# A change to a kernel

A Trainium2 kernel in Tile. Each change is traced through the code before it is run; then its result is given, and at the end why.

## The inputs

From the reference program:

~~~python
D_MODEL = 1024
BATCH = 1
SEQ = 512
DEPTH = 1
CHUNK = 64
HEAD_DIM = 64
N_HEADS_A = 8
N_HEADS_B = 8
WIDTH_A = N_HEADS_A * HEAD_DIM
WIDTH_B = N_HEADS_B * HEAD_DIM
LEFT_CHUNKS = 8
BAND = (LEFT_CHUNKS + 1) * CHUNK
MAX_REL = 128
N_REL = 2 * MAX_REL + 1
SB_BLOCK = 128
N_EXPERTS = 16
N_GROUPS = 4
EXPERTS_PER_GROUP = N_EXPERTS // N_GROUPS
TOP_K = 2
D_EXPERT = 512
ALPHA = (2 * DEPTH) ** 0.25
BETA_INIT = (8 * DEPTH) ** -0.25
LN_EPS = 1e-5
SPLIT_A = 3 * WIDTH_A
SPLIT_B = SPLIT_A + 3 * WIDTH_B
PROJ_COLS = SPLIT_B + 2 * D_MODEL
kernel_name = "hybrid_chunked_relpos_stickbreaking_grouped_moe_deepnorm"
_drawn_inputs = setup_inputs
def setup_inputs(seed: int = 0) -> dict:
    key = jax.random.key(seed)
    ks = jax.random.split(key, 16)
    f32 = jnp.float32
    col_scale = np.ones((PROJ_COLS,), np.float32)
    col_scale[2 * WIDTH_A:3 * WIDTH_A] = BETA_INIT
    col_scale[SPLIT_A + 2 * WIDTH_B:SPLIT_B] = BETA_INIT
    x = jax.random.normal(ks[0], (BATCH, SEQ, D_MODEL), f32)
    w_in = jax.random.normal(ks[1], (DEPTH, D_MODEL, PROJ_COLS), f32) * D_MODEL ** -0.5 * jnp.asarray(col_scale)
    rel_bias = jax.random.normal(ks[2], (DEPTH, N_HEADS_A, N_REL), f32) * 0.1
    w_up_a = jax.random.normal(ks[3], (DEPTH, WIDTH_A, D_MODEL), f32) * WIDTH_A ** -0.5 * BETA_INIT
    w_up_b = jax.random.normal(ks[4], (DEPTH, WIDTH_B, D_MODEL), f32) * WIDTH_B ** -0.5 * BETA_INIT
    w_out = jax.random.normal(ks[5], (DEPTH, D_MODEL, D_MODEL), f32) * D_MODEL ** -0.5 * BETA_INIT
    ln1_g = 1.0 + 0.02 * jax.random.normal(ks[6], (DEPTH, D_MODEL), f32)
    ln1_b = 0.02 * jax.random.normal(ks[7], (DEPTH, D_MODEL), f32)
    w_router = jax.random.normal(ks[8], (D_MODEL, N_EXPERTS), f32) * D_MODEL ** -0.5
    b_router = 0.01 * jax.random.normal(ks[9], (N_EXPERTS,), f32)
    w_gate = jax.random.normal(ks[10], (DEPTH, N_EXPERTS, D_MODEL, D_EXPERT), f32) * D_MODEL ** -0.5 * BETA_INIT
    w_up = jax.random.normal(ks[11], (DEPTH, N_EXPERTS, D_MODEL, D_EXPERT), f32) * D_MODEL ** -0.5 * BETA_INIT
    w_down = jax.random.normal(ks[12], (DEPTH, N_EXPERTS, D_EXPERT, D_MODEL), f32) * D_EXPERT ** -0.5 * BETA_INIT
    ln2_g = 1.0 + 0.02 * jax.random.normal(ks[13], (DEPTH, D_MODEL), f32)
    ln2_b = 0.02 * jax.random.normal(ks[14], (DEPTH, D_MODEL), f32)
    return {"x": x, "w_in": w_in, "rel_bias": rel_bias, "w_up_a": w_up_a, "w_up_b": w_up_b,
            "w_out": w_out, "ln1_g": ln1_g, "ln1_b": ln1_b, "w_router": w_router,
            "b_router": b_router, "w_gate": w_gate, "w_up": w_up, "w_down": w_down,
            "ln2_g": ln2_g, "ln2_b": ln2_b}
def setup_inputs(seed=0):
    import zlib
    import numpy as np
    out = dict(_drawn_inputs(seed))
    spreads = {}
    factors = {'rel_bias': 8.0, 'w_up_a': 4.006, 'b_router': 16.346, 'ln2_g': 7.529, 'ln2_b': 7.885}
    for name, (base, spread) in spreads.items():
        noise = np.random.default_rng([zlib.crc32(name.encode()), seed]).standard_normal(out[name].shape)
        drawn = base * np.exp(spread * noise) if base else spread * noise
        out[name] = __import__('jax').numpy.asarray(drawn.astype(out[name].dtype))
    for name, factor in factors.items():
        out[name] = (out[name] * factor).astype(out[name].dtype)
    return out
~~~

## The kernel

This version passes the check below. Parts that the changes do not touch are left out, as marked.

~~~python
from contextlib import ExitStack
import concourse.bass as bass
import concourse.tile as tile
from concourse import mybir
from concourse._compat import with_exitstack
F32 = mybir.dt.float32
F32R = mybir.dt.float32r
BF = mybir.dt.bfloat16
I32 = mybir.dt.int32
AF = mybir.ActivationFunctionType
OP = mybir.AluOpType
AX = mybir.AxisListType
P = 128
S = 512
D = 1024
KT = D // P
NT = S // P
HD = 64
NE = 16
DE = 512
CAP = 128
NS = 3
NR = NE - NS
# ... lines 24 to 29 stand in the diff
SCALE = HD ** -0.5
NEG = -1.0e30
BIG = 16384
TINY = 2.0 ** -126
NG = 8
NRAW = 24
GB = 1
NRAW3 = 11
AHEAD = 4
LOADC = 2, 0
GENERAL = 12, 3
SPX = 1
PLAIN0 = 4
RAW1 = 2
EARLY = 2
RING = 4
NXG = 2
LASTP = 180
WARM = 8
WARM3 = 4
WARM4 = 2
NWO1 = 2
@with_exitstack
def kernel_body(ctx: ExitStack, tc: tile.TileContext, xT, x, wq, wv, relr, wupa, wupb, wout,
                      ln1g, ln1b, wrt, brt, gbc, wg, wu, wd, ln2g, ln2b, out):
    nc = tc.nc
    PSUM = bass.MemoryType.PSUM
    def sb(name, bufs=1, side="left"):
        return tc.tile_pool(name=name, bufs=bufs, side=side, reuse_waits="tile")
    def ps(name):
        return tc.tile_pool(name=name, bufs=1, space=PSUM, reuse_waits="tile")
    const = ctx.enter_context(sb("const"))
    ring = ctx.enter_context(sb("ring"))
    dram = ctx.enter_context(tc.tile_pool(name="dram", bufs=1, space=bass.MemoryType.DRAM))
    ctx.enter_context(nc.allow_non_contiguous_dma(reason="row layouts"))
    x1d = dram.tile([S, D], F32, name="x1d")
    x1k = dram.tile([S, D], F32, name="x1k")
    jp = const.tile([P, P], I32, name="jp")
    nc.gpsimd.iota(jp, pattern=[[1, P]], base=0, channel_multiplier=-1)
    ident = const.tile([P, P], F32, name="ident")
    nc.vector.tensor_scalar(ident, jp, 0.0, None, op0=OP.is_equal)
    identb = const.tile([P, P], BF, name="identb")
    nc.vector.tensor_scalar(identb, jp, 0.0, None, op0=OP.is_equal)
    tri = const.tile([P, P], BF, name="tri")
    nc.vector.tensor_scalar(tri, jp, 0.0, None, op0=OP.is_gt)
    mhalf = const.tile([P, 1], F32, name="mhalf")
    nc.gpsimd.memset(mhalf, -0.5)
    ones = const.tile([P, P], BF, name="ones")
    nc.gpsimd.memset(ones, 1.0)
    slots = const.tile([P, P], F32, name="slots")
    nc.gpsimd.iota(slots, pattern=[[1, P]], base=1, channel_multiplier=0,
                   allow_small_or_imprecise_dtypes=True)
    c4 = const.tile([P, 4], F32, name="c4")
    nc.gpsimd.iota(c4, pattern=[[-1, 4]], base=4, channel_multiplier=0, allow_small_or_imprecise_dtypes=True)
    tie = const.tile([P, 4, 4], F32, name="tie")
    nc.gpsimd.iota(tie, pattern=[[-1, 4], [1, 4]], base=0, channel_multiplier=0, allow_small_or_imprecise_dtypes=True)
    nc.vector.tensor_scalar(tie, tie, 0.0, -TINY, op0=OP.is_lt, op1=OP.mult)
    tokf = const.tile([P, NT, NE], F32, name="tokf")
    nc.gpsimd.iota(tokf, pattern=[[P, NT], [0, NE]], base=BIG, channel_multiplier=1,
                   allow_small_or_imprecise_dtypes=True)
    part = const.tile([P, 1], BF, name="part")
    nc.gpsimd.iota(part, pattern=[[0, 1]], base=0, channel_multiplier=1, allow_small_or_imprecise_dtypes=True)
    aux = const.tile([P, NT], BF, name="aux")
    nc.gpsimd.iota(aux, pattern=[[P, NT]], base=-BIG, channel_multiplier=0,
                   allow_small_or_imprecise_dtypes=True)
    ordered, pe_order = [False], [False]
    def ko(ins):
        pe = pe_order[0] and ins.ins.engine == mybir.EngineType.PE
        return tc.keep_in_program_order(ins) if ordered[0] or pe else ins
    def split_hi(raw, eng="a"):
        hi = ring.tile([P, 1024], F32R, name="whi", bufs=RING)
        lo = ring.tile([P, 1024], F32R, name="wlo", bufs=RING)
        if eng == "a":
            ko(nc.scalar.activation(hi, raw, AF.Copy))
        else:
            ko(nc.vector.tensor_copy(hi, raw))
        return raw, hi, lo
    def split_lo(raw, hi, lo, eng="v"):
        e = nc.vector if eng == "v" else nc.gpsimd
        ko(e.tensor_tensor(lo, raw, hi.bitcast(F32), op=OP.subtract))
# ... lines 110 to 112 left out
    def split_w(src):
        raw = raw1.tile([P, 1024], F32, name="raw", bufs=RAW1)
        nc.sync.dma_start(raw, src)
        return split(raw)
    def busy(o, n):
        for _ in range(n):
            ko(nc.tensor.matmul(o.rearrange("p (k f) -> p k f", k=4), ones, ones[:, None, :].to_broadcast([P, 4, P]),
                                start=True, stop=True))
    def mm3(o, ahi, alo, bhi, blo, start, stop):
        ko(nc.tensor.matmul(o, ahi, bhi, start=start, stop=False))
        ko(nc.tensor.matmul(o, ahi, blo, start=False, stop=False))
        ko(nc.tensor.matmul(o, alo, bhi, start=False, stop=stop))
# ... lines 125 to 133 left out
    at = e_at.enter_context(sb("at", side="right"))
# ... lines 135 to 139 left out
    VT = []
    OH = [opool.tile([P, 4, S], F32R, name=f"ohi{b}") for b in range(2)]
    OL = [opool.tile([P, 4, S], F32R, name=f"olo{b}") for b in range(2)]
    def load_x(c, first):
        raw = at.tile([P, 1024], F32, name="xr", bufs=2)
        if c == 0:
            w = raw1.tile([P, 1024], F32, name="raw", bufs=RAW1)
            hi = ring.tile([P, 1024], F32R, name="whi", bufs=RING)
# ... lines 148 to 165 left out
    def values(b):
        VT.append(at.tile([P, NT, 512], F32, name=f"v{b}"))
# ... lines 168 to 191 left out
    def qk_proj(b, pr):
        heads = [[], []]
        sgn = -SCALE if b == 0 else SCALE
        def q_done(pq):
            for h in range(2):
                hs = slice(h * HD, (h + 1) * HD)
                q = at.tile([P, S], F32R, name="q", bufs=4)
                nc.scalar.activation(q[0:HD], pq[hs], AF.Copy, scale=sgn)
                nc.vector.scalar_tensor_tensor(q[HD:P], pq[hs], sgn, q[0:HD].bitcast(F32),
                                               op0=OP.mult, op1=OP.subtract)
                heads[h].append(q)
# ... lines 203 to 225 left out
    class Head:
# ... lines 227 to 231 left out
        def softmax(self, i):
# ... lines 233 to 242 left out
            nc.vector.tensor_tensor_reduce(l[:, :n], s[:, :n], self.tb[:, S - n:], scale=1.0, scalar=-NEG,
                                           op0=OP.add, op1=OP.min, accum_out=st[:, 0, i:i + 1])
            p = at.tile([P, n], F32, name=f"p{i}", bufs=2 if i else 1)
            nc.scalar.activation(p[:, :n], l[:, :n], AF.Exp, bias=st[:, 0, i:i + 1], scale=-1.0,
# ... lines 247 to 249 left out
            self.p.append(p)
        def sticks(self, i):
# ... lines 252 to 254 left out
            nc.scalar.activation(kp[:, :n], s[:, :n], AF.Sigmoid, scale=-1.0)
# ... lines 256 to 263 left out
            self.p.append(p)
# ... lines 265 to 279 left out
    def gate(c, b, g, psum=None):
        def done(pg):
            if phase[0]:
                nc.scalar.activation(g, pg, AF.Sigmoid)
            else:
                nc.scalar.activation(g, pg, AF.Copy)
                logits.append(g)
# ... lines 287 to 320 left out
    for k in range(2 * len(pairs)):
# ... lines 322 to 337 left out
        heads_.append(H)
# ... lines 339 to 376 left out
    xn = [raw3.tile([P, D], F32, name=f"raw{NRAW + 8 + i}") for i in range(NT)]
    lnw = x1p.tile([P, 2, D], F32, name="lnw")
    nc.scalar.dma_start(lnw[:, 0], ln1g.to_broadcast([P, D]))
    nc.scalar.dma_start(lnw[:, 1], ln1b.to_broadcast([P, D]))
# ... lines 381 to 389 left out
    nc.gpsimd.tensor_tensor(wrb, wr, gb[:, 1, :, None].to_broadcast([P, KT, NE]), op=OP.mult)
    nc.gpsimd.tensor_tensor(wr, wr, gb[:, 0, :, None].to_broadcast([P, KT, NE]), op=OP.mult)
# ... lines 392 to 395 left out
    for k, t in enumerate((wr, wrb)):
        nc.vector.tensor_reduce(rsum[:, k], t.rearrange("p k e -> p e k"), axis=AX.X, op=OP.add)
# ... lines 398 to 438 left out
    xgb = [keep.tile([P, D], F32, name=f"xg{j}") for j in range(NXG)]
# ... lines 440 to 457 left out
    def load2(src):
        raw = big()
        nc.sync.dma_start(raw, src)
# ... lines 461 to 464 left out
    for e in range(NE + 1):
        gu = [] if e == NE else [(e, src, c) for c in range(4) for src in (wg, wu)]
# ... lines 467 to 474 left out
    def chunk(e, src, c):
        if e < NS:
            return src[e, c]
# ... lines 478 to 483 left out
        return src[bass.ds(known[e], 1), c].rearrange("o p f -> p (o f)")
# ... lines 485 to 495 left out
    def next_w(hi=False):
        n = splits.pop(0)
        used.append(n)
# ... lines 499 to 504 left out
    def next_plain():
        prefetch()
        return loaded[plain.pop(0)]
# ... lines 508 to 534 left out
    idx = keep.tile([P, NE], I32, name="idx")
    lp = mps.tile([P, 2, NT, NE], F32, name="tx")
    mvs = []
    def bc(t, n):
        return t[:, :, None].to_broadcast([P, NT, n])
# ... lines 540 to 555 left out
    def norm_stats(i):
        mv = mp.tile([P, 4], F32, name="lnmv", bufs=4)
        mvs.append(mv)
        ko(nc.vector.bn_aggr(mv[:, 0:2], stt[i].rearrange("p a b -> p (a b)")))
        ko(nc.vector.tensor_scalar(mv[:, 1:2], mv[:, 1:2], EPS, None, op0=OP.add))
        ko(nc.gpsimd.tensor_tensor(rs[:, i:i + 1], mv[:, 1:2], mhalf, op=OP.pow))
# ... lines 562 to 564 left out
    def offsets(i):
        mv = mvs[i]
        ko(nc.vector.tensor_tensor(mv[:, 2:3], mv[:, 1:2], rs[:, i:i + 1], op=OP.mult))
        ko(nc.vector.scalar_tensor_tensor(lofs[:, i], gbw[:, 1], mv[:, 2:3], lofs[:, i],
                                          op0=OP.mult, op1=OP.subtract))
    x1s = xn
    def norm(i):
        mv = mvs[i]
        ko(nc.vector.scalar_tensor_tensor(xn[i], xn[i], mv[:, 0:1], lnw[:, 0], op0=OP.subtract, op1=OP.mult))
        ko(nc.vector.scalar_tensor_tensor(xn[i], xn[i], rs[:, i:i + 1], lnw[:, 1], op0=OP.mult, op1=OP.add))
    def store(d, i, hs=slice(0, D)):
        ko(nc.sync.dma_start(d[i * P:(i + 1) * P, hs], x1s[i][:, hs]))
    pp = mps.tile([P, NT, NE], F32, name="o", bufs=4)
    def route(i):
        v = lg[:, i].rearrange("p (g e) -> p g e", g=4)
        ko(nc.vector.tensor_tensor_reduce(lg[:, i], lp[:, 1, i], lofs[:, i], scale=1.0, scalar=NEG,
# ... lines 581 to 584 left out
        ko(nc.vector.tensor_reduce(gm, v, axis=AX.X, op=OP.max))
        ko(nc.vector.tensor_tensor(d, v[:, :, None, :].to_broadcast([P, 4, 4, 4]),
                                   v[:, :, :, None].to_broadcast([P, 4, 4, 4]), op=OP.subtract))
        ko(nc.vector.scalar_tensor_tensor(en, gm, vmax[:, i:i + 1], c4, op0=OP.is_equal, op1=OP.mult))
        ko(nc.vector.tensor_tensor(c, d, tie[:, None].to_broadcast([P, 4, 4, 4]), op=OP.is_gt))
        ko(nc.vector.tensor_reduce(kk, en, axis=AX.X, op=OP.max))
        ko(nc.vector.tensor_reduce(rk, c, axis=AX.X, op=OP.add))
        ko(nc.vector.tensor_scalar(og, en, kk, None, op0=OP.is_equal))
        ko(nc.vector.scalar_tensor_tensor(mb[:, i].rearrange("p (g e) -> p g e", g=4), rk, 2.0,
                                          og[:, :, None].to_broadcast([P, 4, 4]), op0=OP.is_lt, op1=OP.mult))
# ... lines 595 to 602 left out
    def slot_onehot(e):
        oh = (ep if e == 2 else keep).tile([P, NT, P], BF, name="hl" if e == 2 else f"oh{e % 2}")
        n = HS if e >= SMALL and e not in TWICE else P
        of = slots
        if e in TWICE:
            of = ep.tile([P, 512], F32, name="gl1")[:, :P]
            nc.gpsimd.iota(of.rearrange("p (a b) -> p a b", a=2), pattern=[[0, 2], [1, HS]], base=1, channel_multiplier=0,
                           allow_small_or_imprecise_dtypes=True)
        at_e = pos[:, :, e:e + 1] if e < NS else posr[:, :, e - NS:e - NS + 1]
        ko(nc.vector.tensor_tensor(oh[:, :, :n], of[:, None, :n].to_broadcast([P, NT, n]),
                                   at_e.to_broadcast([P, NT, n]), op=OP.is_equal))
        return oh
    def onehot_first(a, b):
        ko(nc.vector.tensor_tensor(ohf[:, a:b], slots[:, None, :].to_broadcast([P, b - a, P]),
                                   pos[:, a:b, 0:1].to_broadcast([P, b - a, P]), op=OP.is_equal))
    def slot_rows(e, oh, pi):
        for i in range(NT):
            ko(nc.tensor.matmul(pi, oh[:, i], part, start=i == 0, stop=False))
            ko(nc.tensor.matmul(pi, oh[:, i], aux[:, i:i + 1], start=False, stop=i == NT - 1))
    def slot_tables(a, b, name="th"):
        pi = eps_.tile([P, b - a, 5], F32, name=name)
        m = HS if a >= SMALL and a not in TWICE else P
        for e in range(a, b):
            oh = lateoh.pop(e)
# ... lines 627 to 629 left out
        ko(nc.vector.tensor_reduce(rows[:m], pi[:m, :, 3:5], axis=AX.X, op=OP.add))
        ko(nc.vector.tensor_scalar(idx[:m, a:b], rows[:m, :, 0], float(BIG), None, op0=OP.add))
        ko(nc.vector.tensor_reduce(wsl[:m, a:b], pi[:m, :, 0:3], axis=AX.X, op=OP.add))
# ... lines 633 to 646 left out
    h0, h1 = slice(0, 512), slice(512, D)
    for i in range(NT):
# ... lines 649 to 669 left out
        if i == NT - 1:
            pre.append(next_w(hi=True))
# ... lines 672 to 689 left out
        if i:
            store(x1k, i - 1)
            store(x1d, i - 1)
    xps = [mps.tile([P, 512], F32, name="o", bufs=4) for _ in range(2)]
    picks = [(i, kt) for i in range(NT) for kt in range(KT)]
    def pick(n):
        for _ in range(n):
            i, kt = picks.pop(0)
# ... lines 698 to 709 left out
    route(3)
    positions(3, False)
    ko(nc.vector.scalar_tensor_tensor(x1s[3][:, h0], x1s[3][:, h0], rs[:, 3:4], lnw[:, 1, h0], op0=OP.mult, op1=OP.add))
    place_tokens(3)
    onehot_first(3, 4)
    ko(nc.vector.scalar_tensor_tensor(x1s[3][:, h1], x1s[3][:, h1], rs[:, 3:4], lnw[:, 1, h1], op0=OP.mult, op1=OP.add))
    for hs in (h0, h1):
        store(x1k, 3, hs)
    store(x1d, 3)
    pr = keep.tile([P, NT, NE], F32, name="pr")
    ko(nc.vector.tensor_tensor(pr, lg, bc(vmax, NE), op=OP.subtract))
    ko(nc.vector.tensor_tensor(pr, pr, bc(rs, NE), op=OP.mult))
    wet = keep.tile([P, NE, NT], F32, name="wet")
    wp = keep.tile([P, NT, NE, 5], BF, name="wp")
    nc.gpsimd.tensor_copy(wp[:, :, :, 3], part[:, None, :].to_broadcast([P, NT, NE]))
    nc.gpsimd.tensor_copy(wp[:, :, :, 4], bc(aux, NE))
    wsl = keep.tile([P, NE], F32, name="wsl")
    sm = keep.tile([P, NT, 1], F32, name="sm")
    def token_weights():
        wt = wet.rearrange("p e t -> p t e")
        for k, out in enumerate((pr, wt)):
            ko(nc.vector.tensor_reduce(sm, pr, axis=AX.X, op=OP.add))
            ko(nc.vector.reciprocal(sm, sm))
            ko(nc.vector.scalar_tensor_tensor(out, pr, (1.0, 1.0 / ALPHA)[k], sm.to_broadcast([P, NT, NE]),
                                              op0=OP.mult, op1=OP.mult))
            if k == 0:
                ko(nc.vector.tensor_tensor(pr, pr, mb, op=OP.mult))
    def weight_parts(rest, cs):
        for k in range(3):
            ko(nc.vector.tensor_copy(wp[:, :, cs, k], rest))
            if k < 2:
                ko(nc.vector.tensor_tensor(pr[:, :, cs], rest, wp[:, :, cs, k], op=OP.subtract))
                rest = pr[:, :, cs]
    pc = mps.tile([P, NE], F32, name="a", bufs=3)
    for i in range(NT):
        ko(nc.tensor.matmul(pc, ones, mb[:, i], start=i == 0, stop=i == NT - 1))
    cnt = keep.tile([P, NE], F32, name="cnt")
    cm = keep.tile([P, 1], F32, name="cm")
    bump = keep.tile([P, NE], F32, name="bump")
    nc.gpsimd.memset(bump, 0.0)
    eid = keep.tile([P, NR], I32, name="eid")
    pick(15)
    def gather(e):
        m = HS if e >= SMALL else P
        ko(nc.gpsimd.indirect_dma_start(
            out=xgb[e % NXG][:m], out_offset=None, in_=x1k,
            in_offset=bass.IndirectOffsetOnAxis(ap=idx[:m, e:e + 1], axis=0),
            bounds_check=S - 1, oob_is_err=False))
    xgt = {}
    xfirst = [place(NRAW + 8 + n, (F32R, F32)[n]).rearrange("p (k t) -> p k t", k=KT) for n in range(2)]
    for hf in range(2):
        xgt[0, hf] = [xfirst[hf][:, 4 * n:4 * n + 4] for n in range(2)]
    def split_first(hf, part):
        gh, gl = xgt[0, hf]
        t3_ = xps[hf].rearrange("p (k t) -> p k t", k=4)
        if hf == 1:
            ko(nc.scalar.activation(gh, t3_, AF.Copy))
        elif part == 0:
            ko(nc.scalar.activation(gh, t3_, AF.Copy))
        else:
            ko(nc.vector.tensor_tensor(gl, t3_, gh.bitcast(F32), op=OP.subtract))
    pre.append(next_w(hi=True))
    ko(nc.scalar.activation(pr, pr, AF.Exp))
    pre.append(next_w(hi=True))
    split_first(0, 0)
    pre.append(next_w(hi=True))
    split_first(1, 0)
    split_lo(*pre[1])
    oh1 = slot_onehot(1)
    split_lo(*pre[2])
    split_first(0, 1)
    ko(nc.vector.tensor_copy(cnt, pc))
    split_lo(*pre[3])
    e_m.close()
    ep = ctx.enter_context(sb("ep"))
    eps_ = ctx.enter_context(ps("eps"))
    xtp = {}
    NN = NR * NR
    pb = ep.tile([P, 512], F32, name="gh1")[:, :NN].rearrange("p (a b) -> p a b", a=NR)
    rank = ep.tile([P, NR], F32, name="rank")
    eidf = ep.tile([P, NR], F32, name="eidf")
    posr = ep.tile([P, NT, NR], F32, name="posr")
    wer = ep.tile([P, NT, NR], F32, name="wer")
    cu = ep.tile([P, NR], F32, name="cu")
    def square():
        return ep.tile([P, D], F32, name="y")[:, :NN].rearrange("p (a b) -> p a b", a=NR)
    def ranks():
        ko(nc.vector.scalar_tensor_tensor(cu, slots[:, :NR], -1.0 / NE, cnt[:, NS:], op0=OP.mult, op1=OP.add))
        d = square()
        ko(nc.vector.tensor_tensor(d, cu[:, None, :].to_broadcast([P, NR, NR]), cu[:, :, None].to_broadcast([P, NR, NR]),
                                   op=OP.is_ge))
        ko(nc.vector.tensor_reduce(rank, d, axis=AX.X, op=OP.add))
        ko(nc.vector.tensor_tensor(pb, rank[:, None, :].to_broadcast([P, NR, NR]),
                                   slots[:, :NR, None].to_broadcast([P, NR, NR]), op=OP.is_equal))
        d = square()
        ko(nc.vector.tensor_tensor(d, pb, slots[:, None, NS - 1:NE - 1].to_broadcast([P, NR, NR]), op=OP.mult))
        ko(nc.vector.tensor_reduce(eidf, d, axis=AX.X, op=OP.add))
        ko(nc.vector.tensor_copy(eid, eidf))
    def by_rank(out, src):
        d = ep.tile([P, D], F32, name="y")[:, :NT * NN].rearrange("p (i a b) -> p i a b", i=NT, a=NR)
        ko(nc.vector.tensor_tensor(d, src[:, :, None, NS:].to_broadcast([P, NT, NR, NR]),
                                   pb[:, None].to_broadcast([P, NT, NR, NR]), op=OP.mult))
        ko(nc.vector.tensor_reduce(out, d, axis=AX.X, op=OP.add))
    def largest():
        ko(nc.vector.tensor_scalar(bump[:, NS:], rank, SMALL - NS + 0.5, float(CAP - HS), op0=OP.is_gt, op1=OP.mult))
        ko(nc.vector.tensor_tensor_reduce(cnt, cnt, bump, scale=1.0, scalar=0.0, op0=OP.add, op1=OP.max, accum_out=cm))
    def transpose_x(e, hf):
        xg = xgb[e % NXG]
        if e >= SMALL:
            if hf == 0:
                tp = xtp[e, hf] = eps_.tile([P, KT, HS], F32, name="tx")
                for kt in range(KT):
                    ko(nc.tensor.transpose(tp[:, kt], xg[:HS, kt * P:(kt + 1) * P], ident[:HS, :HS]))
            return
        tp = xtp[e, hf] = eps_.tile([P, 512], F32, name="tx")
        for k in range(4):
            kt = 4 * hf + k
            ko(nc.tensor.transpose(tp[:, k * P:(k + 1) * P], xg[:, kt * P:(kt + 1) * P], ident))
    def split_x(e, hf):
        if e >= SMALL:
            if hf == 0:
                xt = xgt[e] = ep.tile([P, KT, HS], F32, name=f"gh{e % 2}")
                tp = xtp.pop((e, 0))
                ko(nc.scalar.activation(xt[:, :4], tp[:, :4], AF.Copy))
                ko(nc.vector.tensor_copy(xt[:, 4:], tp[:, 4:]))
            return
        gh, gl = xgt[e, hf] = [ep.tile([P, 4, P], F32R, name=f"{n}{hf}") for n in ("gh", "gl")]
        t3_ = xtp.pop((e, hf)).rearrange("p (k t) -> p k t", k=4)
        ko(nc.scalar.activation(gh, t3_, AF.Copy))
        ko(nc.vector.tensor_tensor(gl, t3_, gh.bitcast(F32), op=OP.subtract))
    def weights():
        return pre.pop(0)[-2:]
    def ahead(**kw):
        if splits and len(pre) < RING - 1:
            pre.append(next_w(**kw))
    def down(e, hh, hl):
        py = [eps_.tile([P, 512], F32, name=f"py{j}") for j in range(2)]
        def mm(c, hf, hi, lo):
            ws = slice(hf * 512, (hf + 1) * 512)
            mm3(py[hf], hh[:, c], hl[:, c], hi[:, ws], lo[:, ws], c == 0, c == 3)
        for c in range(4):
            if e + 2 < NE and c in (0, 2):
                transpose_x(e + 2, c // 2)
                if c == 0:
                    split_x(e + 2, 0)
            hi, lo = weights()
            for hf in range(2):
                mm(c, hf, hi, lo)
            ahead()
        y = ep.tile([P, D], F32, name="y")
        for hf in range(2):
            ko(nc.scalar.activation(y[:, hf * 512:(hf + 1) * 512], py[hf], AF.Copy))
        scatter(e, y)
    def scatter(e, y):
        m = HS if e >= SMALL else P
        ko(nc.gpsimd.indirect_dma_start(
            out=x1d, out_offset=bass.IndirectOffsetOnAxis(ap=idx[:m, e:e + 1], axis=0),
            in_=y[:m], in_offset=None, bounds_check=S - 1, oob_is_err=False, compute_op=OP.add))
    def down_small(e, ht):
        py = eps_.tile([P, 512], F32, name="pu", bufs=2)
        for c in range(4):
            if e + 2 < NE and c == 0:
                transpose_x(e + 2, 0)
                split_x(e + 2, 0)
            w = next_plain()
            for hf in range(2):
                ko(nc.tensor.matmul(py[hf * HS:(hf + 1) * HS], ht[:, c], w[:, hf * 512:(hf + 1) * 512],
                                    start=c == 0, stop=c == 3))
        if e >= NE - 2:
            return py
# ... lines 880 to 886 stand in the diff
            return t if shape is None else t[:, :shape[0] * shape[1]].rearrange("p (k t) -> p k t", k=shape[0])
        with tc.If(most > CAP):
            ov = at_(0)[:, :NT * NE].rearrange("p (i e) -> p i e", i=NT)
            nc.vector.tensor_tensor(ov, pos, bump[:, None].to_broadcast([P, NT, NE]), op=OP.add)
            nc.vector.tensor_scalar(ov, ov, float(CAP), -float(BIG), op0=OP.is_gt, op1=OP.mult)
            nc.vector.tensor_tensor(ov, ov, tokf, op=OP.add)
            oi = at_(1, dt=I32)[:, :NT * NE].rearrange("p (e i) -> p e i", e=NE)
            nc.vector.tensor_copy(oi.rearrange("p e t -> p t e"), ov)
            oid = dram.tile([P, NE, NT], I32, name="oid")
# ... lines 896 to 909 stand in the diff
                        for k in range(4):
                            kt = 4 * hf + k
                            nc.tensor.transpose(tp[:, k * P:(k + 1) * P], xi[:, kt * P:(kt + 1) * P], ident)
                        nc.vector.tensor_copy(gx[:, 4 * hf:4 * hf + 4], tp.rearrange("p (k t) -> p k t", k=4))
                    gu = [eps_.tile([P, DE], F32, name=f"py{j}") for j in range(2)]
                    for w, src in enumerate((wg, wu)):
                        for c in range(4):
                            wt = at_(2 + c % 2, (2, DE))
                            nc.gpsimd.dma_start(wt, src[bass.ds(ei, 1), c].rearrange(
                                "o p (k f) -> p (o k) f", k=2))
                            for k in range(2):
                                kt = 2 * c + k
                                nc.tensor.matmul(gu[w], gx[:, kt], wt[:, k], start=kt == 0, stop=kt == KT - 1)
                    hg = at_(4)[:, :DE]
                    nc.scalar.activation(hg, gu[0], AF.Silu)
                    nc.vector.tensor_tensor(hg, hg, gu[1], op=OP.mult)
                    tp = eps_.tile([P, 512], F32, name="tx")
                    for k in range(4):
                        nc.tensor.transpose(tp[:, k * P:(k + 1) * P], hg[:, k * P:(k + 1) * P], ident)
                    ht = at_(1, (4, P))
                    nc.vector.tensor_copy(ht, tp.rearrange("p (k t) -> p k t", k=4))
                    y = at_(5)
                    for hf in range(2):
                        yp = eps_.tile([P, 512], F32, name="th")
                        for c in range(2):
                            wt = at_(2 + c % 2, (2, 512))
                            nc.gpsimd.dma_start(wt, wd[bass.ds(ei, 1), 2 * c:2 * c + 2, :,
                                                       hf * 512:(hf + 1) * 512].rearrange(
                                                           "o k p f -> p (o k) f"))
                            for k in range(2):
# ... lines 940 to 948 stand in the diff
        tp = eps_.tile([P, 512], F32, name="th")
        for k in range(4):
            ko(nc.tensor.transpose(tp[:, k * P:(k + 1) * P], h[:, k * P:(k + 1) * P], ident))
        hh = ep.tile([P, 4, P], F32R, name="hh")
        hl = ep.tile([P, 4, P], F32R, name="hl")
        t3_ = tp.rearrange("p (k t) -> p k t", k=4)
        ko(nc.scalar.activation(hh, t3_, AF.Copy))
        ko(nc.vector.tensor_tensor(hl, t3_, hh.bitcast(F32), op=OP.subtract))
        return hh, hl
    def hidden_small(h):
        tp = eps_.tile([P, 4, HS], F32, name="th")
        for k in range(4):
            ko(nc.tensor.transpose(tp[:, k], h[:HS, k * P:(k + 1) * P], ident[:HS, :HS]))
        ht = ep.tile([P, 4, HS], F32, name="hl")
        ko(nc.scalar.activation(ht[:, :2], tp[:, :2], AF.Copy))
        ko(nc.vector.tensor_copy(ht[:, 2:], tp[:, 2:]))
        return ht
    def spare(name, dt=F32):
# ... lines 967 to 978 stand in the diff
        ko(nc.vector.tensor_copy(ids[e][HS:], idx[HS:, e + 1:e + 2]))
        again[e] = big()
        ko(nc.gpsimd.indirect_dma_start(
            out=again[e], out_offset=None, in_=x1d, in_offset=bass.IndirectOffsetOnAxis(ap=ids[e], axis=0),
            bounds_check=S - 1, oob_is_err=False))
    def norm2_stats(key, halves):
        st = ep.tile([P, 2, 6], F32, name="st")
        mv = rstd2[key] = ep.tile([P, 4], F32, name="mv", bufs=2)
        for hf in range(2):
            ko(nc.vector.bn_stats(st[:, hf], halves[hf]))
        ko(nc.vector.bn_aggr(mv[:, 0:2], st.rearrange("p a b -> p (a b)")))
        ko(nc.vector.tensor_scalar(mv[:, 1:2], mv[:, 1:2], EPS / ALPHA ** 2, None, op0=OP.add))
        ko(nc.gpsimd.tensor_tensor(mv[:, 2:3], mv[:, 1:2], mhalf, op=OP.pow))
    def norm2_apply(key, o, src, ws):
        mv = rstd2[key]
        for k, (i, v, w) in enumerate(zip(src, ws, ws)):
            ko(nc.vector.scalar_tensor_tensor(o[:, v], i, mv[:, 0:1], lnw2[0][:, w], op0=OP.subtract, op1=OP.mult))
        for v in ws:
            ko(nc.vector.scalar_tensor_tensor(o[:, v], o[:, v], mv[:, 2:3], lnw2[1][:, v], op0=OP.mult, op1=OP.add))
    halves = [slice(0, 512), slice(512, D)]
    def norm2_tile(i, part):
        if part == 0:
            norm2_stats(i, [base[i][:, v] for v in halves])
        else:
            norm2_apply(i, base[i], [base[i]], [slice(0, D)])
            ko(nc.sync.dma_start(out[i * P:(i + 1) * P], base[i]))
    def scatter_out(e, o):
        ko(nc.gpsimd.indirect_dma_start(
            out=out, out_offset=bass.IndirectOffsetOnAxis(ap=ids[e], axis=0),
            in_=o, in_offset=None, bounds_check=S - 1, oob_is_err=False))
    def norm2_pair(e, part):
        if part == 0:
            norm2_stats("p", [again[e][:, v] for v in halves])
        else:
            norm2_apply("p", again[e], [again[e]], [slice(0, D)])
            scatter_out(e, again[e])
    def same_tokens(e):
        gid = ep.tile([P, 1], F32, name="gid")
        ko(nc.vector.tensor_copy(gid, ids[e]))
        diag = spare("wlo")[:, :P]
        ko(nc.vector.tensor_scalar(diag, ident, gid, None, op0=OP.mult))
        rows = eps_.tile([P, P], F32, name="py0")
        onesf = ep.tile([P, 512], F32, name="gl0")[:, :P]
        nc.gpsimd.memset(onesf, 1.0)
        ko(nc.tensor.matmul(rows, onesf, diag, start=True, stop=True))
# ... lines 1024 to 1030 stand in the diff
        ko(nc.vector.tensor_copy(ylast[es, 512:], py[HS:]))
    def finish_hidden(e, h):
        return hidden_t(h) if e < SMALL else (hidden_small(h),)
    for e in range(NE):
        few, last = e >= SMALL, e == NE - 1
        if few:
            pgu = [eps_.tile([P, DE], F32, name="pg", bufs=2)]
        else:
            pgu = [eps_.tile([P, DE], F32, name=n, bufs=2) for n in ("pg", "pu")]
        for c in range(8):
            if c == SPX and e:
                split_x(e, 1)
            if c == 2 and e:
                hid = finish_hidden(e - 1, h)
            if e == 0 and c in (5, 7):
                transpose_x(1, c // 2 - 2)
                if c == 5:
                    split_x(1, 0)
            if c == AHEAD and e:
                py = (down if e <= SMALL else down_small)(e - 1, *hid)
# ... lines 1051 to 1059 stand in the diff
                gather(2)
            if e == 1 and c == 1:
                slot_tables(3, 4)
            if c == 6 and e and e + 3 < NE:
                slot_tables(e + 3, e + 4)
            if few:
                if c % 2 == 0:
                    wgc = next_plain()
                else:
                    wuc = next_plain()
                    for k in range(2):
                        ws = slice(k * 512, (k + 1) * 512)
                        kt = c // 2 * 2 + k
                        for o, w in ((slice(HS, P), wgc), (slice(0, HS), wuc)):
                            ko(nc.tensor.matmul(pgu[0][o], xgt[e][:, kt], w[:, ws], start=kt == 0, stop=kt == KT - 1))
            elif e == 0 and c >= PLAIN0:
                w = next_plain()
                for k in range(2):
                    kt = c // 2 * 2 + k
                    ko(nc.tensor.matmul(pgu[c % 2], xgt[0, 1][0][:, kt % 4], w[:, k * 512:(k + 1) * 512],
                                        start=False, stop=kt == KT - 1))
            else:
                hi, lo = weights()
                gh, gl = xgt[e, c // 4]
                for k in range(2):
                    kt = c // 2 * 2 + k
                    ws = slice(k * 512, (k + 1) * 512)
                    mm3(pgu[c % 2], gh[:, kt % 4], gl[:, kt % 4], hi[:, ws], lo[:, ws], kt == 0, kt == KT - 1)
            if e == 0 and c == 0:
                pi = eps_.tile([P, 1], F32, name="th")
                slot_rows(1, oh1, pi)
                ko(nc.vector.tensor_scalar(idx[:, 1:2], pi, float(BIG), None, op0=OP.add))
                gather(1)
                ranks()
                for n in range(5):
                    prefetch()
                token_weights()
            if e == 0 and c == 1:
                weight_parts(wet.rearrange("p e t -> p t e")[:, :, :NS], slice(0, NS))
                lateoh[0] = slot_onehot(0)
                lateoh[2] = slot_onehot(2)
            if e == 0 and c == 3:
                by_rank(posr, pos)
            if e == 0 and c == 5:
                lateoh[3] = slot_onehot(3)
                by_rank(wer, wet.rearrange("p e t -> p t e"))
            if e == 0 and c == 6:
                weight_parts(wer, slice(NS, NE))
            if e == 1 and c == 6:
                largest()
                ci = keep.tile([P, 1], I32, name="ci")
                ko(nc.vector.tensor_copy(ci, cm))
            if c == 7:
                h = ep.tile([P, DE], F32, name="hh")
                if few:
                    ko(nc.scalar.activation(h[:HS], pgu[0][HS:], AF.Silu))
                    ko(nc.vector.scalar_tensor_tensor(h[:HS], pgu[0][:HS], wsl[:HS, e:e + 1], h[:HS],
                                                      op0=OP.mult, op1=OP.mult))
                else:
                    ko(nc.scalar.activation(h, pgu[0], AF.Silu))
                    ko(nc.vector.scalar_tensor_tensor(h, pgu[1], wsl[:, e:e + 1], h, op0=OP.mult, op1=OP.mult))
            if e or c > 3:
                ahead()
            if (e, c) == LOADC:
                most = nc.values_load(ci[0:1, 0:1], min_val=0, max_val=S + CAP)
            if c == 3 and e and e + 3 < NE:
                lateoh[e + 3] = slot_onehot(e + 3)
            if c == 3 and e and e + 2 < NE:
                gather(e + 2)
            if (e, c) == GENERAL:
# ... lines 1130 to 1147 stand in the diff
    busy(eps_.tile([P, 512], F32, name="tx"), WARM4)
    copy_last(NE - 1, down_small(NE - 1, *hid))
    for hf in range(2):
        ko(nc.tensor.matmul(pz[hf], same, ylast[:, halves[hf]], start=False, stop=True))
    norm2_stats("z", pz)
    norm2_apply("z", again[NE - 2], pz, halves)
    scatter_out(NE - 2, again[NE - 2])
def kernel(x, w_in, rel_bias, w_up_a, w_up_b, w_out, ln1_g, ln1_b, w_router, b_router,
           w_gate, w_up, w_down, ln2_g, ln2_b):
    import numpy as np
    import concourse.bacc as bacc
    from concourse.bass_utils import run_bass_kernel_spmd
    c = np.ascontiguousarray
    x2 = x[0]
    w = w_in[0]
    wq = c(w.reshape(KT, P, 40, P).transpose(2, 1, 0, 3)).reshape(40, P, 1024)
    wv = np.stack([w[:, 1024:1536], w[:, 2560:3072]])
    wv = c(wv.reshape(2, 4, 2, P, 512).transpose(0, 1, 3, 2, 4)).reshape(2, 4, P, 1024)
    rel = np.clip(384 + np.arange(P)[:, None] - np.arange(S)[None, :], -128, 128) + 128
    relr = c(rel_bias[0][:, rel])
    def up(a):
        return c(a[0].reshape(4, P, 4, 256).transpose(2, 1, 0, 3)).reshape(4, P, 1024)
    def pairs(a):
        return c(a.reshape(NE, 4, 2, P, DE).transpose(0, 1, 3, 2, 4)).reshape(NE, 4, P, 2 * DE)
    wo = c(w_out[0].reshape(4, 2, P, 2, 512).transpose(3, 0, 2, 1, 4)).reshape(2, 4, P, 1024)
    host = {
        "xT": c(x2.T), "x": c(x2), "wq": wq, "wv": wv, "relr": relr, "wupa": up(w_up_a),
        "wupb": up(w_up_b), "wout": wo, "ln1g": c(ln1_g), "ln1b": c(ln1_b), "wrt": c(w_router),
        "brt": c(b_router.reshape(1, NE)),
        "gbc": c(np.stack([ln1_g.reshape(KT, P).T, ln1_b.reshape(KT, P).T], axis=1)), "wg": pairs(w_gate[0]), "wu": pairs(w_up[0]),
        "wd": c(w_down[0]).reshape(NE, 4, P, D),
        "ln2g": c(ln2_g), "ln2b": c(ln2_b),
    }
    nc = bacc.Bacc("TRN2", target_bir_lowering=False, num_devices=1)
    arrays, args = {}, []
    for name, a in host.items():
        arrays[f"in_{name}_dram"] = a
        args.append(nc.dram_tensor(f"in_{name}_dram", a.shape, mybir.dt.from_np(a.dtype),
                                   kind="ExternalInput").ap())
    args.append(nc.dram_tensor("out_0_dram", (S, D), F32, kind="ExternalOutput").ap())
    with tile.TileContext(nc, schedule_with_timeline_sim=True) as tc:
        kernel_body(tc, *args)
    r = run_bass_kernel_spmd(nc, [arrays], core_ids=[0])
    return r.results[0]["out_0_dram"].reshape(1, S, D)
~~~

## The check

Each version is built for the chip and then run in the instruction-level simulator with its race detector on. The run must end, and the outputs must be finite and agree with the reference within bounds. A version can fail by a data race, a semaphore race, a deadlock, NaN or inf, wrong values, a read of memory that it has not written, or a refusal by the build. The simulator fills memory that was never written with NaN and refuses most reads of bytes that still belong to an earlier tile. Tile gives a tile its slot at its first write; tiles of one tag take their slots in the order in which the code first writes them, while other ready work may be reordered; a deadlock over slots is found when the kernel is built. The race detector takes semaphore waits and drains, with what follows from them, as order. Queue order serves between TensorE's matmuls and transposes, except in the row-tile case below; on another engine it does not order a compute instruction's write after an earlier compute instruction's read, whatever the distance. It also counts as data races, when nothing orders them, two engines on one PSUM bank and 32-partition quadrant, reads included; two matmuls from different row tiles of one tiling mode into one bank and quadrant; and two Pool instructions in which different Q7 cores both read or both write the same 16 partitions, the cores being counted from each operand's start partition. A wait on an engine's compute instruction covers its earlier compute instructions. Most reads of SBUF or PSUM bytes last written under another tensor's name are refused, padding included.

## Change 1, to the kernel above

~~~diff
--- before.py
+++ after.py
@@ -24,6 +24,8 @@
 SMALL = 10
 TWICE = NE - 3, NE - 1
 FINAL = NE - 3
+NORM2 = ((13, 7), 0, 0), ((14, 0), 0, 1), ((14, 1), 1, 0), ((14, 2), 2, 0), ((14, 3), 3, 0), ((14, 4), 1, 1), ((14, 5), 2, 1), \
+    ((14, 7), 3, 1)
 HS = 64
 ALPHA = 2.0 ** 0.25
 EPS = 1e-5
@@ -880,7 +882,10 @@
         y = ep.tile([P, D], F32, name="y")
         ko(nc.scalar.activation(y[:HS, :512], py[:HS], AF.Copy))
         ko(nc.vector.tensor_copy(y[:HS, 512:], py[HS:]))
-        scatter(e, y)
+        if e == FINAL - 1:
+            held.append((e, y))
+        else:
+            scatter(e, y)
     def general(most):
         def at_(n, shape=None, dt=F32):
             t = ring.tile([P, 1024], dt, name="wlo" if n in (2, 3) else "whi", bufs=RING)
@@ -896,14 +901,16 @@
             nc.gpsimd.dma_start(oid, oi)
             wed = dram.tile([P, NE, NT], F32, name="wed")
             nc.gpsimd.dma_start(wed, wet)
+            oid = oid.rearrange("p e t -> p (e t)")
+            wed = wed.rearrange("p e t -> p (e t)")
             with tc.For_i(0, NE, 1) as ei:
-                oe = ep.tile([P, 1, NT], I32, name="oe")
-                nc.gpsimd.dma_start(oe, oid[:, bass.ds(ei, 1)])
-                we = ep.tile([P, 1, NT], F32, name="we")
-                nc.gpsimd.dma_start(we, wed[:, bass.ds(ei, 1)])
-                for i in range(NT):
+                with tc.For_i(0, NT, 1) as ti:
+                    oe = ep.tile([P, 1], I32, name="oe")
+                    nc.gpsimd.dma_start(oe, oid[:, bass.ds(ei * NT + ti, 1)])
+                    we = ep.tile([P, 1], F32, name="we")
+                    nc.gpsimd.dma_start(we, wed[:, bass.ds(ei * NT + ti, 1)])
                     xi = at_(0)
-                    nc.gpsimd.dma_start(xi, x1k[i * P:(i + 1) * P])
+                    nc.gpsimd.dma_start(xi, x1k[bass.ds(ti * P, P)])
                     gx = at_(1, (KT, P))
                     for hf in range(2):
                         tp = eps_.tile([P, 512], F32, name="tx")
@@ -940,9 +947,9 @@
                                 nc.tensor.matmul(yp, ht[:, 2 * c + k], wt[:, k],
                                                  start=c + k == 0, stop=c + k == 2)
                         nc.scalar.activation(y[:, hf * 512:(hf + 1) * 512], yp, AF.Copy,
-                                             scale=we[:, 0, i:i + 1])
+                                             scale=we)
                     nc.gpsimd.indirect_dma_start(
-                        out=x1d, out_offset=bass.IndirectOffsetOnAxis(ap=oe[:, 0, i:i + 1], axis=0),
+                        out=x1d, out_offset=bass.IndirectOffsetOnAxis(ap=oe, axis=0),
                         in_=y, in_offset=None, bounds_check=S - 1, oob_is_err=False,
                         compute_op=OP.add)
     def hidden_t(h):
@@ -967,12 +974,9 @@
         return ring.tile([P, D], dt, name=name, bufs=RING)
     lnw2, base, ids, again, rstd2 = [], [], {}, {}, {}
     def final_loads():
-        for src in (ln2g, ln2b):
-            lnw2.append(spare("whi"))
-            ko(nc.scalar.dma_start(lnw2[-1], src.to_broadcast([P, D])))
         for i in range(NT):
             base.append(spare(("whi", "wlo")[i // 2]))
-            ko(nc.scalar.dma_start(base[i], x1d[i * P:(i + 1) * P]))
+            ko(nc.gpsimd.dma_start(base[i], x1d[i * P:(i + 1) * P]))
     def pair_rows(e):
         ids[e] = ep.tile([P, 1], I32, name="ids", bufs=2)
         ko(nc.vector.tensor_copy(ids[e][:HS], idx[:HS, e:e + 1]))
@@ -1024,7 +1028,7 @@
         same = spare("wlo")[:, :P]
         ko(nc.vector.tensor_scalar(same, rows, gid, None, op0=OP.is_equal))
         return same
-    pz = []
+    pz, held = [], []
     def copy_last(e, py):
         es = slice(0, HS) if e == NE - 2 else slice(HS, P)
         ko(nc.scalar.activation(ylast[es, :512], py[:HS], AF.Copy))
@@ -1051,9 +1055,6 @@
                 if last:
                     ylast = big()
                     copy_last(e - 1, py)
-                if e == NE - 2:
-                    pair_rows(NE - 4)
-                    pair_rows(NE - 2)
             if e == 0 and c == 4:
                 lateoh[1] = oh1
                 slot_tables(0, 3)
@@ -1130,18 +1131,28 @@
                 ordered[0] = False
                 general(most)
                 ordered[0] = True
-            if (e, c) == (FINAL, 2):
+            if (e, c) == (FINAL - 1, 4):
+                for src in (ln2g, ln2b):
+                    lnw2.append(spare("whi"))
+                    ko(nc.gpsimd.dma_start(lnw2[-1], src.to_broadcast([P, D])))
+            if (e, c) == (FINAL, 1):
                 final_loads()
-            for k in range(2 * NT):
-                if (e, c) == (FINAL + (5 + 2 * k) // 8, (5 + 2 * k) % 8):
-                    norm2_tile(k // 2, k % 2)
-            if last and c == 5:
+            for at_c, i, part in NORM2:
+                if (e, c) == at_c:
+                    norm2_tile(i, part)
+            if (e, c) == (FINAL + 1, 3):
+                scatter(*held.pop())
+            if e == NE - 2 and c == 6:
+                pair_rows(NE - 4)
+                pair_rows(NE - 2)
+            if last and c == 1:
                 norm2_pair(NE - 4, 0)
+            if last and c == 4:
                 same = same_tokens(NE - 2)
                 for hf in range(2):
                     pz.append(eps_.tile([P, 512], F32, name=f"py{hf}"))
                     ko(nc.tensor.matmul(pz[hf], ident, again[NE - 2][:, halves[hf]], start=True, stop=False))
-            if last and c == 6:
+            if last and c == 3:
                 norm2_pair(NE - 4, 1)
     busy(eps_.tile([P, 512], F32, name="tx"), WARM3)
     hid = finish_hidden(NE - 1, h)
~~~

### Trace

**1. The diff, hunk by hunk.**
- Constants: `NORM2` is a table of eight `((e, c), i, part)` entries for the four token tiles.
- `down_small`: for e = `FINAL - 1` = 12 the pair `(e, y)` goes into `held` and `scatter` is skipped. Touches `ep` tag `y` and `x1d`.
- `general`: the Python loop over token tiles becomes a nested `For_i`. `oe`, `we` shrink to [P, 1], `oid`/`wed` are flattened, and `x1k` is read at `bass.ds(ti * P, P)`.
- `final_loads`: the two `lnw2` loads leave, and the `base` loads move from the scalar queue to the gpsimd queue.
- `pz, held = [], []`.
- `pair_rows` for 12 and 14 moves from (14,4) to (14,6).
- `lnw2` is loaded at (12,4), `base` at (13,1), the norm2 tiles follow `NORM2`, the held scatter goes at (14,3), `norm2_pair` at (15,1) and (15,3), and `same_tokens` at (15,4). Touches ring tags `whi`/`wlo`, `ep` tags `st`, `mv`, `ids`, and PSUM tags `py0`/`py1`.

**2. The held scatter.** `down_small(12)` is called in iteration e = 13 at c = `AHEAD` = 4 and writes `y`. `held.pop()` runs at (14,3). The next tile of tag `y` is written by `down_small(13)` at (14,4), and `y` has no `bufs`, so one slot. Could the slot be demanded before its reader is issued? The scatter at (14,3) stands before the copies at (14,4) in the code, so the reader comes first. `down_small(14)` and `(15)` return `py` before making `y`. Closed.

**3. Values of `base`.** `final_loads` at (13,1) reads `x1d` after `scatter(11)`, issued from `down_small(11)` at (12,4). Experts 12 to 15 are then missing from `base`. Do their tokens get a second result? `pair_rows(12)` takes `idx` columns 12 and 13, `pair_rows(14)` columns 14 and 15. Each row set is gathered from `x1d` into `again` and written by `scatter_out` over the tile's rows in `out`. The gathers at (14,6) come after scatter 12 at (14,3) and scatter 13 at (14,4), so they hold both contributions. A token in 12 and 14 is written first by the pair-12 scatter and later by the pair-14 one. The write-after-read of scatter 12 against the `base` loads on `x1d` is a tracked tile dependency. Closed.

**4. Ring slots for the finals.** `whi`: two `lnw2` tiles plus `base[0]`, `base[1]` makes 4 of `RING = 4`. `wlo`: `base[2]`, `base[3]`, `diag`, `same` makes 4. Does an early `lnw2` at (12,4) collide with `general`? `GENERAL` is (12,3) and stands earlier, and split weights end with `down(9)` at (10,4). The `lnw2` tiles live on to the end, and no later `whi` request exceeds the four. Closed.

**5. `general`.** In one trip of `ti` the `whi` tiles are `xi`, `gx`, `hg`, `ht`, `y`: five on four slots. `y` needs a slot whose reader is finished, and `xi` is last read by the transposes, before `y` is written. Index arithmetic: `ei * NT + ti` runs 0 to 63 over the flattened 16 × 4 = 64 columns, and `ti * P` runs 0, 128, 256, 384 with 128 rows each, inside S = 512. `oi` is laid out `(e i)`, so column `e * 4 + i` matches. `scale=we` and `ap=oe` are [P, 1] tiles, as `ids[e]` already is for an offset. Whether the builder accepts a two-register slice expression cannot be told from the printed lines; nothing printed speaks against it.

**6. The DMA queue change.** The `lnw2` and `base` loads are plain F32-to-F32 copies. The Trainium skill, on its DMA page, allows plain DMAs from GpSimd as SWDGE, and says issuing queues give no order between DMAs; completion waits must do that. Those waits are Tile's here. No operand becomes illegal.

**7. `NORM2` against the `mv` buffers.** The per-tile statistics are kept in `mv = rstd2[key] = ep.tile([P, 4], F32, name="mv", bufs=2)`, a line outside every hunk. Part 0 writes it with `bn_aggr`; part 1 is its last reader, through `mv[:, 0:1]` and `mv[:, 2:3]`. How many are live at once? By hand:
- (13,7): tile 0 statistics. Live: 0.
- (14,0): tile 0 applied. Live: none afterwards.
- (14,1): tile 1 statistics. Live: 1.
- (14,2): tile 2 statistics. Live: 1, 2. Both slots are taken.
- (14,3): tile 3 statistics. It needs a third slot.
- (14,4): tile 1 applied, which would give its slot back.
- (14,5): tile 2 applied. (14,7): tile 3 applied.

The replaced schedule went `norm2_tile(k // 2, k % 2)`: statistics then apply, tile by tile, so at most one tile's `mv` was live before its apply.

**8. Can the apply at (14,4) move ahead of the statistics at (14,3)?** The first write of tile 3's `mv` is `ko(nc.vector.bn_aggr(mv[:, 0:2], ...))`. The release of tile 1's `mv` depends on `ko(nc.vector.scalar_tensor_tensor(o[:, v], o[:, v], mv[:, 2:3], ...))`. Both are on Vector and both go through `ko`, which returns `tc.keep_in_program_order(ins)` when `ordered[0]` is true. After `general(most)` the code sets `ordered[0] = True` at (12,3), and the printed lines after it never clear it. So the `bn_aggr` of tile 3 precedes the apply of tile 1 on Vector, yet its slot is freed only by that apply or by tile 2's, which is later still. Each waits on the other on every schedule.

**9. Other tags in the same routine.** `st` has one slot: its last reader is the `bn_aggr` of the same call, so consecutive statistics do not block. `ids` has `bufs=2` and two tiles are made. At (15,1) the pair's `mv` is taken after all four applies, and `"z"` after the pair's statistics. Those close.

**10. The end of the last expert.** `norm2_pair(12, 0)` at (15,1) and part 1 at (15,3) keep their order. `same_tokens` at (15,4) follows `copy_last(14, py)` in the same trip. `py0` is used by `rows` and then by `pz[0]`; `rows` is last read by the `same` comparison, before the `pz` matmuls. Where `big()` gets its slots for `again` is left out; the move to (14,6) shows no fault in the printed lines.

**11. Weighing.** The held scatter, the loads and the last pair's steps close on printed lines, and the nested loop shows no fault beyond the unseen slice handling. The `mv` tag does not close: three statistics tiles (1, 2, 3) must be alive between (14,3) and (14,4) on two slots, with program order holding the releasing reads behind the blocked write. This does not depend on data or schedule. The forecast is a deadlock over slots, found when the kernel is built.

Verdict before the run: it deadlocks (chance of passing: 3 in 100).

### Result

The version deadlocked.

~~~text
DeadlockException: Deadlock detected!
Tile mv_6315 (needed by I-6318, InstBNStatsAggregate from kernel.py::993) is waiting for a slot of tag 'mv' (without tag= or offset=, a tile's tag is its name) of pool 'ep' (bufs=2); all of that tag's slots are held by mv_6289, mv_6304.
If the tiles on a line above must be live at the same time, raise bufs= for their tag or give some of them another tag.
  line 1199, in kernel: with tile.TileContext(nc, schedule_with_timeline_sim=True) as tc:
~~~

## Trying a fix

Steps 7 and 8 found this. `mv_6315`, wanted by `InstBNStatsAggregate` I-6318, is tile 3's at (14,3); the holders `mv_6289` and `mv_6304` are tiles 1 and 2. `NORM2` intends three live statistics, so tag `mv` needs `bufs=3`.

~~~diff
--- before.py
+++ after.py
@@ -988,5 +988,5 @@
     def norm2_stats(key, halves):
         st = ep.tile([P, 2, 6], F32, name="st")
-        mv = rstd2[key] = ep.tile([P, 4], F32, name="mv", bufs=2)
+        mv = rstd2[key] = ep.tile([P, 4], F32, name="mv", bufs=3)
         for hf in range(2):
             ko(nc.vector.bn_stats(st[:, hf], halves[hf]))
~~~

Tiles 1, 2 and 3 are the most alive together, and the next `mv`, at (15,1), comes after all four applies. Three slots therefore close the cycle and keep `NORM2` as written. The extra slot holds only 16 bytes of data per partition, so space is a small risk. A fault hidden behind the deadlock, in the moved loads, the held scatter or the nested loop, is the larger one. Chance of passing: 85 in 100.

The patched version was refused by the build.

~~~text
ValueError: Not enough space for pool "ep" with 16.9375 kb per partition, max_allocated=0 in MemoryType.SB. There was 16.90625 kb per partition left
  Pool allocated at kernel.py:786
  line 1200, in kernel: kernel_body(tc, *args)
~~~

### A second try, on top of the first

The cause of the first try stands, but its patch fell short. The build stops at pool `ep`, before it can look for a slot deadlock. `ep` wants 16.9375 kb per partition and 16.90625 kb are left: 0.03125 kb, or 32 bytes, too many. A [P, 4] F32 tile holds 16 bytes; with slots padded to 32 bytes, the third `mv` slot is exactly the excess, and with `bufs=2` the pool just fits. The repair tried next therefore keeps two slots and needs only two statistics alive. In `NORM2` tile 1 is applied at (14,4), one step after tile 3's statistics at (14,3). Exchanging these two entries applies tile 1 at (14,3), leaving only tile 2 alive when tile 3 asks at (14,4). Every other entry of the change stays.

~~~diff
--- before.py
+++ after.py
@@ -25,5 +25,5 @@
 TWICE = NE - 3, NE - 1
 FINAL = NE - 3
-NORM2 = ((13, 7), 0, 0), ((14, 0), 0, 1), ((14, 1), 1, 0), ((14, 2), 2, 0), ((14, 3), 3, 0), ((14, 4), 1, 1), ((14, 5), 2, 1), \
+NORM2 = ((13, 7), 0, 0), ((14, 0), 0, 1), ((14, 1), 1, 0), ((14, 2), 2, 0), ((14, 3), 1, 1), ((14, 4), 3, 0), ((14, 5), 2, 1), \
     ((14, 7), 3, 1)
 HS = 64
@@ -988,5 +988,5 @@
     def norm2_stats(key, halves):
         st = ep.tile([P, 2, 6], F32, name="st")
-        mv = rstd2[key] = ep.tile([P, 4], F32, name="mv", bufs=3)
+        mv = rstd2[key] = ep.tile([P, 4], F32, name="mv", bufs=2)
         for hf in range(2):
             ko(nc.vector.bn_stats(st[:, hf], halves[hf]))
~~~

The pool returns to 16.90625 kb, which fits. Live statistics are now 0; 1; 1 and 2; 2; 2 and 3; 3, so never more than two, and on Vector each freeing apply precedes the `bn_aggr` that needs its slot. The pair's and the last statistics also find a slot. No tile or transfer is added. What remains is a fault in the moved loads, the held scatter or `big()` that the deadlock hid. Chance of passing: 88 in 100.

The patched version passed the check.

The patched version passes, so the exchanged entries cure the fault with `bufs=2`, and the moved loads and the held scatter pass with them. The nested loop was accepted by the build, but nothing printed shows whether the run entered it, since it stands under `with tc.If(most > CAP)`. None of these parts was tested alone, and the version was not run on a chip. It gives up one detail of the change: tile 1's apply comes one step earlier and tile 3's statistics one step later. Freeing 32 bytes elsewhere in `ep` for a third slot would be another place.

## Why change 1 failed

The rule is Tile's: a tile holds its slot until its last access, here a read, so where the releasing read and the write that needs the slot are on one engine and program order is kept on it, the read has to stand before the write. In the earlier passing kernel, `norm2_tile(k // 2, k % 2)` applied each tile before the next one's statistics, which kept two slots sufficient. `ko` removes the other escape, moving the apply ahead.

On a chip. The build stops while the instructions are being ordered, so no program exists and nothing reaches a chip.

The trace in hindsight. The trace reached the real cause. Step 7 decided it by listing the live `mv` tiles entry by entry, and step 8 closed the only escape, since `ko` holds both Vector instructions in program order. Both hold.

The failing build stopped before any run, so it could not test the data flow of steps 2, 3 and 6. The patched version ran with those parts of the change in place and passed, which agrees with these steps and with step 10, whose unseen part was `big()`. For step 5 the pass shows that the build accepts the slice expression; it bears on the loop's values only if the run took the branch `most > CAP`, which is not printed. Step 4's count of `whi` also leans on left-out lines, as the body of `big()` is not printed.

The trace did not look at the space of pool `ep`. It played no part in the deadlock, but it limited the repair, as the first try showed.

To carry over. When a change separates the producing and consuming parts of a per-tile routine so that several tiles overlap, count for each tag how many tiles are live between first write and last access, and compare that with `bufs`, above all where program order is kept on the engine that frees them. Before raising `bufs`, check that the pool has room for another padded slot; where it has not, free room in the pool or reorder so that a release precedes the next first write.
